# A change to a kernel

A Trainium2 kernel in raw Bass. Each change is traced through the code before it is run; then its result is given, and at the end why.

## The inputs

From the reference program:

~~~python
D_MODEL = 1024
BATCH = 1
SEQ = 512
DEPTH = 1
HEAD_DIM = 64
A_HEADS = 8
DIL_PATTERNS = ((128, 1), (512, 4), (2048, 16))
DIL_BLOCK = 128
B_HEADS = 8
B_KV_HEADS = 2
B_GROUP = B_HEADS // B_KV_HEADS
CMP_LEN = 32
CMP_STRIDE = 16
CMP_HIDDEN = 128
SEL_BLOCK = 64
SEL_TOPN = 16
SEL_Q_CHUNK = 64
CMP_OVERLAP = (1.0, 2.0, 2.0, 2.0, 1.0)
WIN_LEN = 512
WIN_BLOCK = 128
N_BRANCH = 3
REL_BUCKETS = 32
REL_MAX_DIST = 2048
N_HEADS_TOTAL = A_HEADS + B_HEADS
FFN_HIDDEN = ((-(-8 * D_MODEL // 3)) + 255) // 256 * 256
RMS_EPS = 1e-6
A_WIDTH = A_HEADS * HEAD_DIM
B_WIDTH = B_HEADS * HEAD_DIM
KV_WIDTH = B_KV_HEADS * HEAD_DIM
GATE_WIDTH = B_HEADS * N_BRANCH
IN_SPLITS = (A_WIDTH, A_WIDTH, A_WIDTH, B_WIDTH, KV_WIDTH, KV_WIDTH, KV_WIDTH, KV_WIDTH, KV_WIDTH, KV_WIDTH, GATE_WIDTH)
IN_WIDTH = sum(IN_SPLITS)
SCALE = HEAD_DIM ** -0.5
DEPTH_2 = 2
GRID_W = 64
CTX_LEN = 256
AXIS_DIM = HEAD_DIM // 2
ROPE_THETA = 10000.0
EPS = 1e-6
Q_BLOCK = 128
N_MOD = 6
GLA_HEADS = 4
def setup_inputs(seed=0):
    out = dict(first_inputs(seed))
    for name, value in second_inputs(seed + 1).items():
        if name != "x":
            out[name + "_2"] = value
    return out
def setup_inputs(seed=0):
    import zlib
    import numpy as np
    out = dict(_drawn_inputs(seed))
    spreads = {}
    factors = {'norm1_g': 4.904,
     'rel_bias': 3.523,
     'cmp_k_b1': 8.0,
     'cmp_v_b1': 5.941,
     'norm2_g': 3.127,
     'norm_mix_2': 5.705,
     'norm_ffn_2': 3.452,
     'gla_gate_b_2': 4.685,
     'gla_out_norm_2': 8.0,
     'att_q_norm_2': 8.0,
     'att_k_norm_2': 8.0,
     'swa_sink_2': 8.0,
     'swa_q_norm_2': 8.0,
     'swa_k_norm_2': 8.0,
     'router_group_b_2': 7.654,
     'router_expert_b_2': 7.583}
    for name, (base, spread) in spreads.items():
        noise = np.random.default_rng([zlib.crc32(name.encode()), seed]).standard_normal(out[name].shape)
        drawn = base * np.exp(spread * noise) if base else spread * noise
        out[name] = jnp.asarray(drawn.astype(out[name].dtype))
    for name, factor in factors.items():
        out[name] = (out[name] * factor).astype(out[name].dtype)
    return out
~~~

## The kernel

This version passes the check below. Parts that the changes do not touch are left out, as marked.

~~~python
from contextlib import ExitStack
import itertools
import numpy as np
import concourse.bass as bass
from concourse import mybir
F32 = mybir.dt.float32
U8, U32, I32 = mybir.dt.uint8, mybir.dt.uint32, mybir.dt.int32
ALU = mybir.AluOpType
ACT = mybir.ActivationFunctionType
AXX = mybir.AxisListType.X
P = 128
D = 1024
DK = D // P
SEQ, CTX = 512, 256
ST, CT = SEQ // P, CTX // P
NT = ST + CT
# ... lines 17 to 22 left out
KC, VC, KSL, VSL, KW, VW, GL = (2048 + 128 * i for i in range(7))
# ... lines 24 to 27 left out
ROW = 640
# ... lines 29 to 34 left out
NEXP, NGRP, EXH = 16, 4, 256
# ... lines 36 to 41 left out
SLOT = 2048
# ... lines 43 to 88 left out
    def __init__(self, sem):
        self.sem, self.total = sem, 0
    def reserve(self, n):
        base = self.total
        self.total += n
        return base
class Chain:
    def __init__(self, eng, sem):
        self.eng, self.sem, self.n = eng, sem, 0
    def step(self, ins):
        ins.then_inc(self.sem, 1)
        self.n += 1
    def wait(self):
        if self.n:
            self.eng.wait_ge(self.sem, self.n)
class Banks:
    def __init__(self, k, owners, first=0, count=8, lane=0, turn=0):
        self.k, self.owners, self.first, self.count, self.turn = k, owners, first, count, turn
        self.full_sem, self.taken_sems = k.lanes[lane]
        self.full = self.full_sem.reserve(len(owners))
        self.base = {e: self.taken_sems[e].reserve(sum(o == e for o in owners)) for e in ("act", "dve")}
    def bank(self, u):
        return self.k.ps[:, (self.first + (u + self.turn) % self.count) % 8, :]
# ... lines 112 to 114 left out
    def taken(self, eng, v):
        o = self.owners[v]
        eng.wait_ge(self.taken_sems[o].sem, self.base[o] + self.owners[:v + 1].count(o))
# ... lines 118 to 126 left out
    def __init__(self, k):
        self.k = k
# ... lines 129 to 137 left out
    def __init__(self, k, *parts):
        super().__init__(k)
        self.parts = parts
# ... lines 141 to 154 left out
class Ring:
    def __init__(self, k):
        self.k, self.loads, self.next = k, [], 0
        self.landed_at, self.count = [], [0] * SLOTS
        self.early, self.behind = set(), {}
# ... lines 160 to 167 left out
    def await_landed(self, pe, n):
        pe.wait_ge(self.k.landed[n % SLOTS], self.landed_at[n])
# ... lines 170 to 186 left out
    def load(self, sp, n):
        for place, src in self.loads[n]:
            sp.dma_start(place(self.slot(n)), src).then_inc(self.k.landed[n % SLOTS], 16)
# ... lines 190 to 198 left out
    src = w[k0 * P:(k0 + kn) * P, c0:c0 + cn].rearrange("(c p) n -> p c n", p=P)
    return k.rg.plan([(lambda s: s[:, 0:kn * cn].rearrange("p (c n) -> p c n", c=kn), src)])
class Linear(Stage):
    def __init__(self, k, lhs, nk, w, width, tiles, take, owners=None, rows=P, norm=None):
        super().__init__(k)
        self.lhs, self.tiles, self.take_fn, self.nk, self.rows = lhs, tiles, take, nk, rows
        self.blocks = []
# ... lines 206 to 210 left out
        self.banks = Banks(k, owners or alternate(n))
        done = lambda eng, i: self.banks.taken(eng, n - len(tiles) + i)
        self.norm = norm(done) if callable(norm) else norm and TileNorm(k, norm, done, 0 if n == 8 else 4, inside=True)
        self.stores = callable(norm)
        self.begun, self.between, self.after = 0, None, None
# ... lines 216 to 218 left out
    def begin(self, pe, tiles):
        self.begun = tiles
        c0, cn, slots = self.blocks[0]
        k0, kn, n = slots[0]
        self.k.rg.await_landed(pe, n)
        w = self.k.rg.slot(n)[:, 0:kn * cn].rearrange("p (c n) -> p c n", c=kn)
        for i, t in enumerate(self.tiles[:tiles]):
            for c in range(kn):
                pe.matmul(self.banks.bank(i)[:, 0:cn], self.lhs(k0 + c, t), w[:, c, :], start=(c == 0), stop=False)
    def tensor(self, pe):
        k, u0 = self.k, 0
        for c0, cn, slots in self.blocks[:-1] if self.norm else self.blocks:
            for si, (k0, kn, n) in enumerate(slots):
                k.rg.await_landed(pe, n)
# ... lines 233 to 275 left out
        for c0, cn, _ in self.blocks:
# ... lines 277 to 293 left out
class DownBySeven(Stage):
# ... lines 295 to 317 left out
        self.norm = norm(self.tile_done)
# ... lines 319 to 348 left out
    def tensor(self, pe):
        k, both = self.k, (0, 1)
        low2, high1, high2 = self.quadrant(1, 0), self.quadrant(0, 1), self.quadrant(1, 1)
        low1 = self.quadrant(0, 0)
        for j in range(3):
            k.rg.await_landed(pe, self.b11[j])
            self.part(pe, "P1", high1, self.loaded(self.b11, j), j, both).then_inc(k.parts_full.sem, 1)
        self.after_sum(pe, ("T1", 2))
        for j in range(3):
            self.part(pe, "P5", self.extra, self.blended(j), j, both, 0 if j else 9).then_inc(k.parts_full.sem, 1)
# ... lines 359 to 370 left out
            self.part(pe, "P7", low1, self.blended(j), j, both, (5, 1, 0)[j]).then_inc(k.parts_full.sem, 1)
# ... lines 372 to 476 left out
        self.norm = TileNorm(k, norm, self.tile_done, 0, inside=True)
        self.between, self.after = None, None
# ... lines 479 to 582 left out
class GatedBySeven(Stage):
    SUMS = "S1", "S2", "S4", "T1", "T2", "S3", "T3", "T4"
    def __init__(self, k, w, tiles, norm, gates, gates_landed=None):
# ... lines 586 to 593 left out
        first = 0 if n == 2 else 4
        late = [(4 - first) + (v + (2 if n == 3 else 0)) % 4 for v in range(2 * n)]
        self.banks = [u % 8 for u in range(5 * n)] + late
# ... lines 597 to 606 left out
        self.full, self.copied = k.parts_full.reserve(len(self.PARTS)), k.firsts_copied.reserve(n)
        self.norm = TileNorm(k, norm, self.tile_done, first, inside=True)
# ... lines 609 to 615 left out
    def after_copy(self, eng, i):
        eng.wait_ge(self.k.firsts_copied.sem, self.copied + i + 1)
    def after_reads(self, eng, p, i):
        if p == "P1":
            self.after_copy(eng, i)
        elif p in ("P2", "P3"):
            self.after_add(eng, p, i)
        elif p in ("P6", "P5"):
            self.after_add(eng, p, i, 1)
        else:
            self.after_add(eng, p, i, "gated")
    def tile_done(self, eng, t):
        if t % 2:
            self.after_add(eng, "P4", t // 2, "total")
        else:
            self.after_add(eng, "total", t // 2, 0)
    def rows(self, kh, odd):
# ... lines 633 to 635 left out
    def bank(self, *name):
        return self.k.ps[:, self.banks[self.PARTS.index(name)], :]
# ... lines 638 to 674 left out
    def vector(self, dve, ch):
# ... lines 676 to 683 left out
        def add(name, out, a, op=ALU.add):
# ... lines 685 to 703 left out
        for i in range(n):
            self.after_part(dve, "P2", i)
            self.after_copy(dve, i)
# ... lines 707 to 713 stand in the diff
        self.after_sum(dve, "T2")
        made(b21, b21, t2)
# ... lines 716 to 746 left out
    def scalar(self, act, ch):
        for i in range(self.n):
            self.after_part(act, "P1", i)
            both = self.k.Z[:, 5120 + 2 * D * i:5120 + 2 * D * (i + 1)].rearrange("p (a n) -> p a n", a=4)
            act.activation(both, self.bank("P1", i).unsqueeze(1).to_broadcast((P, 4, 512)), ACT.Copy).then_inc(self.k.firsts_copied.sem, 1)
        self.norm.scalar(act, ch)
def copy(eng, name, out, src, scale=None):
    if name == "act":
        return eng.activation(out, src, ACT.Copy, scale=1.0 if scale is None else scale)
    if scale is None:
        return eng.tensor_copy(out, src)
    return eng.tensor_scalar(out, src, scale, None, ALU.mult)
class Norm(Stage):
    def __init__(self, k, sets, banks=8):
        super().__init__(k)
        self.sets = sets
        self.tiles = [t for ts, _, _ in sets for t in ts]
        self.units = [(i, c) for i in range(len(sets)) for c in range(DK)]
        self.banks = Banks(k, alternate(len(self.units)), 0, banks)
        self.sq = k.norm_squares.reserve(len(self.tiles))
        self.rt = k.norm_roots.reserve(1)
        self.hn = k.norm_rows.reserve(len(self.tiles))
# ... lines 769 to 777 left out
    def vector(self, dve, ch):
# ... lines 779 to 781 left out
        dve.tensor_scalar(k.ss2[:, t0:t1], k.ss[:, t0:t1], 1.0 / D, EPS, ALU.mult, ALU.add).then_inc(k.norm_mean.sem, 1)
# ... lines 783 to 785 left out
        for i, t in enumerate(self.tiles):
            dve.tensor_scalar(k.HN[:, t, :], k.X[:, t, :], k.rstd[:, t:t + 1], None, ALU.mult).then_inc(k.norm_rows.sem, 1)
        self._take(dve, "dve")
    def tensor(self, pe):
        k = self.k
        for u, (i, c) in enumerate(self.units):
            ts = self.sets[i][0]
            if c == 0:
                pe.wait_ge(k.norm_rows.sem, self.hn + self.tiles.index(ts[-1]) + 1)
# ... lines 795 to 798 left out
    def _take(self, eng, name):
        k = self.k
        for u, (i, c) in enumerate(self.units):
            if self.banks.owners[u] != name:
                continue
            ts, gain, shift = self.sets[i]
# ... lines 805 to 814 left out
def norm_stage(k, sets, banks=8):
# ... lines 816 to 818 left out
class TileNorm(Stage):
    def __init__(self, k, sets, ready, first, hn=None, inside=False):
        super().__init__(k)
        self.sets, self.ready = sets, ready
        self.tiles = [t for ts, _, _ in sets for t in ts]
        self.hn = k.HN if hn is None else hn
# ... lines 825 to 827 left out
        self.units = [(i, t, c) for i, x in enumerate(sets) for t in x[0][::2] for c in range(0, DK, 2)]
        self.banks = Banks(k, alternate(len(self.units)), first, 4, lane=2)
        n = len(self.tiles)
        self.squares, self.roots, self.rows = k.norm_squares.reserve(n), k.norm_roots.reserve(n), k.norm_rows.reserve(n)
    def scalar(self, act, ch):
        for i in range(len(self.tiles)):
            self.square(act, i)
            for p in self.behind.get(i, ()):
                self.take(act, "act", p)
        for p in self.rest:
            self.take(act, "act", p)
    def square(self, act, i):
        k, t = self.k, self.tiles[i]
        self.ready(act, i)
        act.activation(self.hn[:, t, :], k.X[:, t, :], ACT.Square, accum_out=k.ss[:, t:t + 1]).then_inc(k.norm_squares.sem, 1)
        act.wait_ge(k.norm_squares.sem, self.squares + i + 1)
        act.activation(k.ss2[:, t:t + 1], k.ss[:, t:t + 1], ACT.Sqrt, scale=1.0 / D, bias=k.eps).then_inc(k.norm_roots.sem, 1)
    def tile(self, dve, ch, i):
# ... lines 846 to 849 left out
        dve.tensor_scalar(self.hn[:, t, :], k.X[:, t, :], k.rstd[:, t:t + 1], None, ALU.mult).then_inc(k.norm_rows.sem, 1)
# ... lines 851 to 859 left out
    def turn(self, pe, p):
        k = self.k
        pe.wait_ge(k.norm_rows.sem, self.rows + 2 * p + 2)
        for u in range(4 * p, 4 * p + 4):
            i, t, c = self.units[u]
            self.banks.may_fill(pe, u)
            for j in range(4):
                at = (c + j // 2) * P
                last = pe.transpose(self.banks.bank(u)[:, j * P:(j + 1) * P], self.hn[:, t + j % 2, at:at + P], k.ident[:, :])
            self.banks.filled(last)
    def take(self, eng, name, p):
        k = self.k
        for u in range(4 * p, 4 * p + 4):
# ... lines 873 to 875 left out
            _, gain, shift = self.sets[i]
# ... lines 877 to 887 left out
class SoloNorm(TileNorm):
    def __init__(self, k, sets, ready, first):
        Stage.__init__(self, k)
        self.ready, self.hn = ready, k.HN
        self.tiles = [t for ts, _, _ in sets for t in ts]
        self.scales = [(gain, shift) for ts, gain, shift in sets for _ in ts]
        n = len(self.tiles)
        self.banks = Banks(k, alternate(2 * n), first, 4, lane=2)
        self.squares, self.roots, self.rows = k.norm_squares.reserve(n), k.norm_roots.reserve(n), k.norm_rows.reserve(n)
    def turn(self, pe, i):
        k, t = self.k, self.tiles[i]
        pe.wait_ge(k.norm_rows.sem, self.rows + i + 1)
        for u in (2 * i, 2 * i + 1):
            self.banks.may_fill(pe, u)
            for j in range(4):
                at = (u % 2 * 4 + j) * P
                last = pe.transpose(self.banks.bank(u)[:, j * P:(j + 1) * P], self.hn[:, t, at:at + P], k.ident[:, :])
            self.banks.filled(last)
    def take(self, eng, name, i):
        k, t = self.k, self.tiles[i]
        gain, shift = self.scales[i]
# ... lines 909 to 920 left out
    def taken(self, pe, i):
        self.banks.taken(pe, 2 * i)
        self.banks.taken(pe, 2 * i + 1)
class RowAndTileNorm:
# ... lines 925 to 931 stand in the diff
            else:
                eng.wait_ge(k.row_normed.sem, self.rows + i - 1)
        self.norm = TileNorm(k, sets, ready, 0, hn, inside=True)
        self.behind, self.pairs = {1: [0], 2: [1]}, self.norm.pairs
        self.ctx_landed = ctx_landed
    def scalar(self, act, ch):
# ... lines 938 to 940 left out
        for i in range(ST):
            self.done(act, i)
            act.activation(self.hn[:, i, :], k.X[:, i, :], ACT.Square, accum_out=k.ss[:, i:i + 1]).then_inc(k.row_squares.sem, 1)
# ... lines 944 to 949 stand in the diff
            self.norm.take(act, "act", p)
# ... lines 951 to 966 left out
    def turn(self, pe, p):
        self.norm.turn(pe, p)
    def tensor(self, pe):
        self.norm.tensor(pe)
    def gpsimd(self, pool):
        k = self.k
# ... lines 973 to 984 stand in the diff
        self.units = units
        self.banks = Banks(k, alternate(len(units)))
    def tensor(self, pe):
        for u, (src, rows, tiles, dst, scale) in enumerate(self.units):
# ... lines 989 to 993 left out
        for u, (src, rows, tiles, dst, scale) in enumerate(self.units):
# ... lines 995 to 1002 left out
class PairAttention(Stage):
    def __init__(self, k, packs, width, probs, off_t, sbufs, tbanks, recips, loads=None, side=None, before=0):
        super().__init__(k)
        self.before, self.then = before, None
        self.packs, self.loads, self.sbufs, self.side, self.recips = packs, loads or [], sbufs, side, recips
# ... lines 1008 to 1014 left out
        turn = 0
# ... lines 1016 to 1032 left out
        self.wide, self.width = width > 512, width
# ... lines 1034 to 1046 left out
        self.add = k.packs_added.reserve(sum(not pk["first"] for pk in packs))
# ... lines 1048 to 1059 left out
    def S(self, i, h):
        n = self.units[i][2]["n"]
        if self.wide:
            both = self.k.ps[:, 0:3, :].rearrange("p b n -> p (b n)")
            return both[:, h * self.width:h * self.width + n]
        return self.k.ps[:, h, 0:n]
    def score_pieces(self, u, h):
        at, out = 0, []
        for kT, kn, q in u["keys"]:
            done = 0
            while done < kn:
                place = at + (h * self.width if self.wide else 512 * h)
# ... lines 1072 to 1078 left out
        return u.get("tiles") or [(ui, 0, u["n"])]
# ... lines 1080 to 1142 left out
                for a in range(self.packs[pi]["tiles"]):
# ... lines 1144 to 1188 left out
                    m = 2 * self.packs[pi]["tiles"]
# ... lines 1190 to 1199 left out
                act.activation(self.raw(pi), self.split(pi, self.O(self.packs[pi]["tiles"] * P)),
                               ACT.Copy).then_inc(k.out_taken.sem, 1)
# ... lines 1202 to 1255 left out
                    m = self.packs[pi]["tiles"]
# ... lines 1257 to 1273 left out
                self.t.take(r, dve.tensor_tensor(raw, self.split(pi, self.t.bank(r)[:, 0:pk["tiles"] * P]), raw, ALU.mult))
# ... lines 1275 to 1280 left out
                m = 2 * pk["tiles"]
# ... lines 1282 to 1296 left out
                shape = (P, pk["tiles"], 2, 64)
# ... lines 1298 to 1307 left out
        for h, src in enumerate(self.loads[q]):
# ... lines 1309 to 1328 left out
def keep_awake(pe, k, bank, n):
    for _ in range(n):
        pe.matmul(k.ps[:, bank, 0:P], k.ident[:, :], k.ident[:, :], start=True, stop=True)
class Load(Stage):
    def __init__(self, k, pairs):
        super().__init__(k)
        self.pairs = pairs
        self.base = k.small_landed.reserve(16 * len(pairs))
    def gpsimd(self, pool, ch):
        for dst, src in self.pairs:
# ... lines 1339 to 1341 left out
    def __init__(self, k):
        super().__init__(k)
        self.clear = k.step_done.reserve(1)
# ... lines 1345 to 1360 left out
    def __init__(self, k, A, dram, bank, slots, acc, biases):
        self.k, self.A, self.dram, self.bank, self.slots, self.acc, self.biases = k, A, dram, bank, slots, acc, biases
        n = len(self.ROUNDS)
        self.last = [next(h for h in range(self.HOOKS) if 16 * i + 15 in self.steps(h)) for i in range(n)]
        self.landed = [k.mod_landed[s].reserve(16 * len(range(s, n * DK, len(slots)))) for s in range(len(slots))]
        self.bias, self.used = k.mod_bias_landed.reserve(64 * n), k.mods_used.reserve(n * DK)
        self.full, self.added = k.mods_full.reserve(n), k.mods_added.reserve(n)
        self.turned, self.taken = k.mods_turned.reserve(n), k.mods_taken.reserve(n)
        self.stored = k.mods_stored.reserve(16 * 16)
# ... lines 1370 to 1377 left out
        k, A = self.k, self.A
# ... lines 1379 to 1395 left out
        for i, last in enumerate(self.last):
# ... lines 1397 to 1430 left out
        for i, last in enumerate(self.last):
# ... lines 1432 to 1453 left out
        for i, last in enumerate(self.last):
# ... lines 1455 to 1463 left out
    def __init__(self, k, x, sets, pairs):
        super().__init__(k)
        self.x, self.pairs = x, pairs
        self.small = k.small_landed.reserve(16 * len(pairs))
        self.set_eps = k.step_done.reserve(1)
        def ready(eng, i):
            if i == 0:
                eng.wait_ge(k.step_done.sem, self.set_eps + 1)
            eng.wait_ge(k.x_landed_in[i], 16)
        self.norm = TileNorm(k, sets, ready, 0)
# ... lines 1474 to 1476 left out
        for dst, src in self.pairs:
# ... lines 1478 to 1503 left out
    def __init__(self, k, table, hot, buf):
        super().__init__(k)
        self.table, self.hot, self.buf = table, hot, buf
        self.banks = Banks(k, ["dve"] * 4, 4, 4, lane=2)
        self.units = [(s, c0, min(512, ROW - c0)) for s in range(2) for c0 in (0, 512)]
# ... lines 1509 to 1518 left out
    def __init__(self, k, buf, dram, spread, rows):
        super().__init__(k)
        self.buf, self.dram, self.spread, self.rows = buf, dram, spread, rows
        self.stored = k.small_landed.reserve(16)
# ... lines 1523 to 1529 left out
    def __init__(self, k, A, kraw, vraw):
        super().__init__(k)
        self.raw, self.slots, self.w1 = [kraw, vraw], [], [A["cmp_k_w1"][0], A["cmp_v_w1"][0]]
        self.blk_ready = k.step_done.reserve(2)
        self.hid_full = k.psum_full.reserve(2)
        self.hid_done = k.gates_done.reserve(2)
        self.kc_full = k.psum_full.reserve(2)
        self.blk = [k.cmpblk(i) for i in range(2)]
        self.hid = k.cmphid
# ... lines 1539 to 1576 left out
    def taken(self, dve):
        k = self.k
        dve.wait_ge(k.psum_full.sem, self.kc_full + 1)
        dve.tensor_copy(k.kcmp[:, :], k.ps[:, 4, 0:NCMP])
        dve.wait_ge(k.psum_full.sem, self.kc_full + 2)
        dve.tensor_copy(k.vcmp[0:NCMP, :], k.ps[0:NCMP, 5, 0:2 * HD])
# ... lines 1583 to 1603 left out
        self.banks = Banks(k, owners, 0, 4, lane=1)
# ... lines 1605 to 1613 left out
        for u, (b, kind, at, n, t, _, _) in enumerate(self.units):
# ... lines 1615 to 1638 left out
        b, kind, at, n, t, dst, scale = self.units[u]
# ... lines 1640 to 1677 left out
    def __init__(self, k, zw, parts, tmp, rope):
        super().__init__(k)
        self.zw, self.parts, self.tmp, self.rope = zw, parts, tmp, rope
        self.asked = k.norm_mean.reserve(len(parts))
        self.got = k.norm_roots.reserve(len(parts))
# ... lines 1683 to 1695 left out
    def vector_part(self, dve, ch, i, squares=None, table=None):
        k, rope = self.k, self.rope if table is None else table
        z = k.Zb(self.zw)
        for tiles, c0, heads, groups in self.parts[i:i + 1]:
# ... lines 1700 to 1745 left out
        self.heads, self.pairs, self.rows_stored = heads, pairs, rows_stored
# ... lines 1747 to 1750 left out
        self.blocks = [(c0, cn, [plan_columns(k, w, k0, 4, c0, cn) for k0 in (0, 4)])
                       for c0, cn in ((EQ, 512), (EK, 256), (GV, 512), (GR, 512))]
# ... lines 1753 to 1804 left out
        last = self.rank_part(pe, 1, n // 2 if self.begun else 0, n, t0)
# ... lines 1806 to 1890 left out
    def turn(self, pe):
        k = self.k
        pe.wait_ge(k.gla_k.sem, self.kpart + 8)
        for i, (d, t0) in enumerate(self.turns):
            u = self.at["turn", i]
            self.gla.may_fill(pe, u)
            for j in range(4):
                t, p = t0 + j // 2, j % 2
                last = pe.transpose(self.gla.bank(u)[:, j * P:(j + 1) * P], k.gKD[:, d, p, t * P:(t + 1) * P], k.ident[:, :])
            self.gla.filled(last)
# ... lines 1901 to 1919 left out
        before = [self.ORDER[d].index(t) for d in range(2)]
# ... lines 1921 to 1924 left out
        for odd in range(2):
# ... lines 1926 to 1941 left out
        for i, (src, dst, ts, scale) in enumerate(self.pairs):
# ... lines 1943 to 1955 left out
        self.copied = 0
# ... lines 1957 to 1964 left out
        ch.step(act.activation(k.gE, k.gE, ACT.Exp, scale=-1.0))
# ... lines 1966 to 2162 left out
class Loading(Stage):
    def __init__(self, k, pairs):
        super().__init__(k)
        self.pairs = pairs
        self.base = k.gate_rows.reserve(16 * len(pairs))
    def gpsimd(self, pool, ch):
        for dst, src in self.pairs:
            pool.dma_start(dst, src).then_inc(self.k.gate_rows.sem, 16)
# ... lines 2171 to 2215 stand in the diff
        eng.wait_ge(self.k.rows_stored.sem, self.stored + 16 * self.n)
    def await_spilled(self, eng):
        eng.wait_ge(self.k.spilled.sem, self.spilled + 16 * self.n)
class Router(Stage):
    def __init__(self, k, l, tiles, stores, rows_gate):
        super().__init__(k)
        self.l, self.tiles, self.stores, self.rows_gate = l, tiles, stores, rows_gate
        self.lots = [(0, len(tiles) - 2), (len(tiles) - 2, len(tiles))]
        self.banks = Banks(k, ["act", "dve", "dve"], 0 if len(tiles) == NT else 4, 4)
        self.e = k.step_done.reserve(4)
        self.gate = k.small_landed.reserve(16 * len(rows_gate))
        self.freed = k.places_free.reserve(1)
    def gpsimd(self, pool, ch):
        k = self.k
        self.stores.await_consts(pool)
# ... lines 2231 to 2236 stand in the diff
    def first_logits(self, pe, norm):
        for p in range(len(self.tiles) // 2 - 1):
            norm.pair_taken(pe, p)
        self.logits(pe, 0)
        keep_awake(pe, k=self.k, bank=norm.banks.first + 3, n=9)
    def logits(self, pe, u):
        k, (a, b) = self.k, self.lots[u]
        for x in range(2):
            for j in range(4):
                c = 2 * j + x
                at = (self.l * DK + c) * 20
                last = pe.matmul(self.banks.bank(u)[32 * j:32 * j + 32, 0:(b - a) * P], k.rwflat[:, at:at + 32],
                                 k.HT[:, c, a * P:b * P], start=(x == 0), stop=(x == 1))
        self.banks.filled(last)
    def tensor(self, pe):
        k = self.k
        self.stores.norm.pair_taken(pe, len(self.tiles) // 2 - 1)
        self.logits(pe, 1)
        for u, (a, b) in enumerate(self.lots):
            self.banks.taken(pe, u)
            for i in range(a, b):
# ... lines 2258 to 2264 stand in the diff
        self.banks.await_full(act, 0)
        self.banks.take(0, act.activation(k.rT[:, 0:self.lots[0][1] * P],
                                                 self.banks.bank(0)[:, 0:self.lots[0][1] * P], ACT.Copy))
# ... lines 2268 to 2273 stand in the diff
            ch.step(ins)
            ch.wait()
# ... lines 2276 to 2279 left out
        self.stores.await_consts(dve)
# ... lines 2281 to 2341 left out
class Dispatch(Stage):
    def __init__(self, k, n, router):
        super().__init__(k)
        self.n, self.m, self.router = n, quads_bound(n * P), router
        self.banks = Banks(k, ["dve"] * 5)
        self.hot = k.step_done.reserve(3)
        self.ready = k.lists_ready.reserve(1)
        self.tokens = k.tokens_ready.reserve(1)
        self.gathers = None
    def tensor(self, pe):
        k, n, mo = self.k, self.n, self.k.mo
        self.router.stores.await_consts(pe)
        pe.wait_ge(k.step_done.sem, self.hot + 1)
# ... lines 2355 to 2361 stand in the diff
            last = pe.matmul(self.banks.bank(2)[32 * j:32 * j + 32, 0:P], mo.quad_hot[:, u, :], mo.row_hot[:, u, :],
# ... lines 2363 to 2368 left out
    def gpsimd(self, pool, ch):
        pool.wait_ge(self.k.tokens_ready.sem, self.tokens + 1)
        self.gathers(pool)
    def vector(self, dve, ch):
# ... lines 2373 to 2425 left out
        dve.tensor_copy(k.row_token[:, 0:m], k.row_pair[:, 0:m]).then_inc(k.tokens_ready.sem, 1)
# ... lines 2427 to 2433 left out
class ExpertLoads:
    def __init__(self, k, l, A, router, dispatch, gu_full, y_full, y_stored, back, late_back, gates):
        self.k, self.w, self.m, self.gu_full, self.y_full, self.y_stored = k, A["experts"][l], dispatch.m, gu_full, y_full, y_stored
        self.n0 = k.rg.lend(self)
        self.router, self.freed, self.lists = router, router.freed, dispatch.ready
        self.raised = [t.sem for t in k.gu_landed + k.down_landed if t.reserve(1 if l == 0 else 0) == 0]
        self.gu_landed = [t.reserve(32 * len(range(a, NEXP, PLACES))) for a, t in enumerate(k.gu_landed)]
        self.down_landed = [t.reserve(16 * len(range(a, NEXP, DOWNS))) for a, t in enumerate(k.down_landed)]
        self.back, self.late_back, self.gates = back, late_back, gates
        self.tiles_back, self.late_tiles_back = k.tiles_back.reserve(16 * len(back)), k.late_tiles_back.reserve(16 * len(late_back))
        self.gates_landed = k.gates_landed.reserve(16 * len(gates))
        self.early = []
    def fill(self, sp):
        k = self.k
        for landed in self.raised:
            sp.drain().then_inc(landed, 1)
# ... lines 2450 to 2454 left out
        self.router.stores.await_rows(sp)
        for landed in self.first_gathers:
            sp.wait_ge(landed[0], landed[1] + 16)
# ... lines 2458 to 2473 left out
        for dst, src in self.gates:
            sp.dma_start(dst, src).then_inc(k.gates_landed.sem, 16)
        sp.wait_ge(self.y_full[0], self.y_full[1] + self.m - 1)
        for dst, src in self.back:
            sp.dma_start(dst, src).then_inc(k.tiles_back.sem, 16)
        self.await_stored(sp)
        self.combine.rows_landed(sp, 0)
        for dst, src in self.late_back:
            sp.dma_start(dst, src).then_inc(k.late_tiles_back.sem, 16)
# ... lines 2483 to 2760 left out
    def __init__(self, k, tiles, y, out, back):
        super().__init__(k)
        self.back, back.combine = back, self
        self.tiles, self.y, self.out = tiles, y, out
        n = len(tiles)
        self.stored = k.out_stored.reserve(16 * n)
        self.landed = [k.token_landed[i].reserve(32) for i in range(n)]
        self.done = k.both_done.reserve(n)
# ... lines 2769 to 2939 left out
    def place(self, u):
        if u < 2 * ST:
            return u // 2, OQ + 512 * (u % 2), 512, 8, 8 * u
        t = u - 2 * ST
        return t, OK_, 256, 2, 8 * 2 * ST + 2 * t
# ... lines 2945 to 3103 left out
def two_blocks(nc, A, C, out, scratch):
    ctx = ExitStack()
    with ctx:
# ... lines 3107 to 3111 left out
        def tally(name):
            return Tally(sem(name))
# ... lines 3114 to 3120 left out
        k.ps = ctx.enter_context(nc.psum_tensor("ps", [P, 8, 512], F32))
# ... lines 3122 to 3160 left out
        T = k.T
# ... lines 3162 to 3229 left out
        k.landed = [sem(f"weights_landed_{i}") for i in range(SLOTS)]
# ... lines 3231 to 3249 left out
        k.down_landed = [tally(f"down_landed_{i}") for i in range(DOWNS)]
        k.gate_copied, k.up_copied, k.down_copied = ({n: tally(f"{w}_copied_by_{n}") for n in ("scalar", "vector")}
                                                     for w in ("first_rows", "last_rows", "down"))
# ... lines 3253 to 3259 stand in the diff
        k.token_landed = [tally(f"token_rows_landed_{i}") for i in range(NT)]
        k.y_stored = tally("y_stored")
        k.out_stored = tally("out_stored")
# ... lines 3263 to 3268 stand in the diff
        k.mod_landed = [tally(f"mod_weights_landed_{i}") for i in range(3)]
        k.mod_bias_landed, k.mods_used = tally("mod_bias_landed"), tally("mods_used")
# ... lines 3271 to 3279 left out
        def bc(ap, n, off=0, parts=P):
            return bass.AP(tensor=ap.tensor, offset=ap.offset + off, ap=[[0, parts], [1, n]])
        table = T[0:33, 10752:10768]
        hot = T[0:33, 9472:9472 + 2 * ROW].rearrange("p (a n) -> p a n", a=2)
        first = [(k.ident[:, :], C["ident"]), (k.gains[:, :, :], A["gains"]), (table, A["table"]), (hot, C["hot"]), (k.cc[:, :, :], A["cc"])]
# ... lines 3285 to 3297 left out
        seq, allt, ctxt = list(range(ST)), list(range(NT)), list(range(ST, NT))
        def cols_of(ts):
            return slice(ts[0] * P, (ts[-1] + 1) * P)
        def gain(i):
# ... lines 3302 to 3314 left out
        def turned(at, dst, scale=None):
# ... lines 3316 to 3318 left out
        blocks = [[turned(KC, rawT[:, 0, :]), turned(VC, rawT[:, 1, :]), turned(KSL, qkT[:, 12, :]), rows(VSL, P)],
# ... lines 3320 to 3325 left out
        projection = InProjection(k, A["w_in"][0], blocks, small, Compress(k, A, rawT[:, 0, :], rawT[:, 1, :]),
# ... lines 3327 to 3342 left out
        packs, loads = [], []
# ... lines 3344 to 3381 left out
        def mod_sets(l, w, both):
# ... lines 3383 to 3387 left out
            sets = [(seq, gcol(0), col(k.mc[:, l], 0, m * DK))]
            return sets + ([(ctxt, gcol(1), col(k.mc[:, l], 1, m * DK))] if both else [])
        away = scratch["away"].rearrange("(t p) n -> p t n", p=P)
        start = Load(k, [(rowgain, bc(A["norm_f_g"], D)), (k.X[:, ST:NT, :], A["ctx_2"][0].rearrange("(t p) n -> p t n", p=P))])
        rows = k.Z[:, D:7 * D].rearrange("p (t n) -> p t n", n=D)
        shrink = DownBySeven(k, hidT, A["w_down"][0], wide[:, SLOTS * SLOT:SLOTS * SLOT + 5632],
                             k.Z[:, 7 * D:7 * D + 2816].rearrange("p (c n) -> p c n", n=256),
                             lambda done: RowAndTileNorm(
                                 k, mod_sets(0, 0, True)[::-1], rowgain, rows, done, (k.small_landed, start.base + 32),
                                 away, [(evenrope, C["rope"])]))
        add(Together(k, start, shrink))
        def gate_loads(l, m, n, to=None):
# ... lines 3400 to 3408 stand in the diff
            projection = head[-1]
            first, late = ([(0, 3), (4, 6)], [(3, 4)]) if l == 0 else ([(0, 2)], [(2, 4)])
            router = Router(k, l, tiles, projection.row_stores, gate_loads(1, 5, 1, mo.rowgate.unsqueeze(1)) if l else [])
            dispatch = Dispatch(k, len(tiles), router)
# ... lines 3413 to 3432 left out
        for rr in range(4):
            for ts, lo, kt in ((seq, 0, allt), (ctxt, SEQ, ctxt)):
# ... lines 3435 to 3442 left out
                packs.append(dict(units=us, tiles=len(ts), first=True, out=k.HT[:, 4 + rr, cols_of(ts)], gate=None, sink=None))
        even = PairAttention(
            k, packs, 768, T[:, 3840:6912].rearrange("p (b h n) -> p b h n", b=2, h=2), 6912, 1, 4, T[:, 10752:11264])
# ... lines 3446 to 3452 stand in the diff
        oqT = T[:, 0:8 * SEQ].rearrange("p (b n) -> p b n", n=SEQ)
        okT = T[:, 4096:4864]
        moe(0, allt, head, lambda y, w: CombineProject(
# ... lines 3456 to 3458 left out
        for rr in range(8):
# ... lines 3460 to 3469 left out
            packs.append(dict(units=us, tiles=ST, first=True, out=k.HT[:, rr, 0:SEQ], gate=None,
                              sink=lambda h, rr=rr: k.sink[:, 8 * h + rr:8 * h + rr + 1], sinks=k.sink[:, rr:rr + 9:8]))
        odd = PairAttention(k, packs, 640, T[:, 4864:7424].rearrange("p (b h n) -> p b h n", b=2, h=2), 7424, 1, 4,
# ... lines 3473 to 3479 stand in the diff
        block = ctx.enter_context(nc.Block())
        @block.sync
        def _(sp):
            k.rg.fill(sp)
        @block.tensor
        def _(pe):
# ... lines 3486 to 3489 left out
        def _(dve):
# ... lines 3491 to 3495 left out
        def _(act):
# ... lines 3497 to 3501 left out
        def _(pool):
# ... lines 3503 to 3511 left out
def lay_out(inputs):
# ... lines 3513 to 3526 left out
    both = np.stack([gate, up], 5).transpose(0, 1, 2, 4, 3, 5, 6).reshape(2, NEXP, 2, P, SLOT)
# ... lines 3528 to 3544 left out
def build(nc, inputs):
    arrays, A, C = {}, {}, {}
    for dst, src, tag in ((A, lay_out(inputs), "in"), (C, shape_constants(), "const")):
        for n, v in src.items():
            arrays[f"{tag}_{n}"] = v
            dst[n] = nc.dram_tensor(f"{tag}_{n}", v.shape, mybir.dt.from_np(v.dtype), kind="ExternalInput").ap()
    out = nc.dram_tensor("out_x", (1, SEQ, D), F32, kind="ExternalOutput").ap()
    scratch = {"bias": nc.dram_tensor("bias_rows", (16, ROW), F32, kind="Internal").ap(),
               "spread": nc.dram_tensor("bias_spread", (16, P, ROW), F32, kind="Internal").ap(),
               "h": [nc.dram_tensor(f"moe_rows_{l}", (n * P, D), F32, kind="Internal").ap() for l, n in enumerate((NT, ST))],
               "y": [nc.dram_tensor(f"moe_out_{l}", (quads_bound(n * P), P, D), F32, kind="Internal").ap()
                     for l, n in enumerate((NT, ST))],
               "away": nc.dram_tensor("rows_away", (NT * P, D), F32, kind="Internal").ap(),
               "mods": nc.dram_tensor("mod_rows", (2, 2, 6144), F32, kind="Internal").ap()}
    stages = two_blocks(nc, A, C, out, scratch)
    return arrays, stages
def kernel(**inputs):
# ... lines 3562 to 3564 left out
    arrays, _ = build(nc, inputs)
    r = run_bass_kernel_spmd(nc, [arrays], core_ids=[0])
    return r.results[0]["out_x"]
~~~

## The check

Each version is built for the chip and then run in the instruction-level simulator with its race detector on. The run must end, and the outputs must be finite and agree with the reference within bounds. A version can fail by a data race, a semaphore race, a deadlock, NaN or inf, wrong values, a read of memory that it has not written, or a refusal by the build. The simulator fills memory that was never written with NaN and refuses most reads of bytes that still belong to an earlier tile.

## Change 1, to the kernel above

~~~diff
--- before.py
+++ after.py
@@ -707,7 +707,6 @@
             add(("P2", i), self.result(2 * i)[:, 0:512], self.bank("P2", i))
         made(self.s3, self.rows(0, 0), self.rows(0, 1))
         made(b12, b22, b12)
-        self.row_stores.raise_gains(dve)
         for i in range(n):
             self.after_part(dve, "P3", i)
             add(("P3", i), self.result(2 * i)[:, 512:D], self.bank("P3", i))
@@ -925,7 +924,7 @@
     def __init__(self, k, sets, gain, hn, done, ctx_landed, away, late):
         self.k, self.gain, self.hn, self.done, self.away, self.late = k, gain, hn, done, away, late
         self.squares, self.roots, self.rows = k.row_squares.reserve(ST), k.row_roots.reserve(ST), k.row_normed.reserve(ST)
-        self.stored = k.small_landed.reserve(16 * (ST + 1 + len(late)))
+        self.stored, self.stored_last = k.small_landed.reserve(16 * ST), k.last_row_stored.reserve(16 * (1 + len(late)))
         def ready(eng, i):
             if i < 2:
                 eng.wait_ge(ctx_landed[0].sem, ctx_landed[1])
@@ -944,6 +943,10 @@
             act.wait_ge(k.row_squares.sem, self.squares + i + 1)
             act.activation(k.ss2[:, i:i + 1], k.ss[:, i:i + 1], ACT.Sqrt, scale=1.0 / D, bias=k.eps).then_inc(k.row_roots.sem, 1)
             self.norm.square(act, i + 2)
+            if i == ST - 1:
+                act.dma_start(self.away[:, i, :], k.X[:, i, :]).then_inc(k.last_row_stored.sem, 16)
+                for dst, src in self.late:
+                    act.dma_start(dst, src).then_inc(k.last_row_stored.sem, 16)
             for p in self.behind.get(i, ()):
                 self.norm.take(act, "act", p)
         for p in self.norm.rest:
@@ -973,12 +976,11 @@
         pool.dma_start(self.away[:, ST:NT, :], k.X[:, ST:NT, :]).then_inc(k.small_landed.sem, 16)
         for i in range(ST):
             pool.wait_ge(k.row_normed.sem, self.rows + i + 1)
-            if i == ST - 1:
-                for dst, src in self.late:
-                    pool.dma_start(dst, src).then_inc(k.small_landed.sem, 16)
-            pool.dma_start(self.away[:, i, :], k.X[:, i, :]).then_inc(k.small_landed.sem, 16)
+            if i < ST - 1:
+                pool.dma_start(self.away[:, i, :], k.X[:, i, :]).then_inc(k.small_landed.sem, 16)
     def rows_stored(self, eng):
-        eng.wait_ge(self.k.small_landed.sem, self.stored + 16 * (ST + 1 + len(self.late)))
+        eng.wait_ge(self.k.small_landed.sem, self.stored + 16 * ST)
+        eng.wait_ge(self.k.last_row_stored.sem, self.stored_last + 16 * (1 + len(self.late)))
 class Transposes(Stage):
     def __init__(self, k, units):
         super().__init__(k)
@@ -2171,45 +2173,45 @@
     def landed(self, eng):
         eng.wait_ge(self.k.gate_rows.sem, self.base + 16 * len(self.pairs))
 class RowStores(Stage):
-    def __init__(self, k, l, norm, gain, mods, rows_out, away):
+    FIRST = 4
+    def __init__(self, k, l, norm, rows_out, away):
         super().__init__(k)
         n = len(norm.tiles)
-        self.norm, self.rows_out, self.away, self.l = norm, rows_out, away, l
-        spare = k.Z[:, 4096:4096 + D]
-        both = [(k.Z[:, 11264:11264 + D], k.Z[:, 12288:12288 + D]), (k.T[:, 6144:6144 + D], k.T[:, 7168:7168 + D])]
-        self.sets = both[:len(mods)]
-        self.gain, self.loads = spare, [(spare, gain)]
-        for (g, shift), (shift_row, scale_row) in zip(self.sets, mods):
-            self.loads += [(shift, shift_row), (g, scale_row)]
-        self.landed = k.row_mods_landed.reserve(16 * len(self.loads))
-        self.ready = k.row_gains_ready.reserve(len(self.sets))
+        self.l, self.norm, self.rows_out, self.away = l, norm, rows_out, away
         self.consts = k.small_landed.reserve(64)
         self.stored, self.spilled = k.rows_stored.reserve(16 * n), k.spilled.reserve(16 * n)
+        self.turned, self.copied = k.rows_turned.reserve(2 * n), k.rows_copied.reserve(2 * n)
         self.n = n
     def place(self, i):
         return self.k.Z[:, 5120 + D * i:5120 + D * (i + 1)]
+    def bank(self, u):
+        return self.k.ps[:, 5 + u % 2, :]
+    def turn(self, pe, a, b):
+        k = self.k
+        for u in range(a, b):
+            t = self.norm.tiles[u // 2]
+            if u >= 2:
+                pe.wait_ge(k.rows_copied.sem, self.copied + u - 1)
+            for j in range(4):
+                last = pe.transpose(self.bank(u)[:, j * P:(j + 1) * P], k.HT[:, 4 * (u % 2) + j, t * P:(t + 1) * P], k.ident[:, :])
+            last.then_inc(k.rows_turned.sem, 1)
+    def copy(self, act, a, b):
+        k = self.k
+        for u in range(a, b):
+            act.wait_ge(k.rows_turned.sem, self.turned + u + 1)
+            act.activation(self.place(u // 2)[:, 512 * (u % 2):512 * (u % 2) + 512], self.bank(u), ACT.Copy).then_inc(k.rows_copied.sem, 1)
     def gpsimd(self, pool, ch):
         k, mo = self.k, self.k.mo
-        for dst, src in self.loads:
-            pool.dma_start(dst, src).then_inc(k.row_mods_landed.sem, 16)
         for dst, src in ((mo.iota, k.C["iota"]), (mo.token, k.C["token"]), (mo.before, k.C["before"]), (mo.pace, k.C["pace"][:, self.l, :])):
             pool.dma_start(dst, src).then_inc(k.small_landed.sem, 16)
-        pool.wait_ge(k.row_gains_ready.sem, self.ready + len(self.sets))
         for i, t in enumerate(self.norm.tiles):
-            gain, shift = self.sets[0 if t < ST else 1]
-            row = self.place(i)
             pool.wait_ge(k.norm_rows.sem, self.norm.rows + i + 1)
             pool.dma_start(self.away[:, t, :], k.X[:, t, :]).then_inc(k.spilled.sem, 16)
-            ch.step(pool.tensor_tensor(row, self.norm.hn[:, t, :], gain, ALU.mult))
-            ch.wait()
-            ch.step(pool.tensor_tensor(row, row, shift, ALU.add))
-            ch.wait()
-            pool.dma_start(self.rows_out[t * P:(t + 1) * P, :], row).then_inc(k.rows_stored.sem, 16)
-    def raise_gains(self, dve):
-        k = self.k
-        dve.wait_ge(k.row_mods_landed.sem, self.landed + 16 * len(self.loads))
-        for gain, _ in self.sets:
-            dve.scalar_tensor_tensor(gain, gain, 1.0, self.gain, ALU.add, ALU.mult).then_inc(k.row_gains_ready.sem, 1)
+    def store(self, pool):
+        k = self.k
+        for i, t in enumerate(self.norm.tiles):
+            pool.wait_ge(k.rows_copied.sem, self.copied + 2 * i + 2)
+            pool.dma_start(self.rows_out[t * P:(t + 1) * P, :], self.place(i)).then_inc(k.rows_stored.sem, 16)
     def await_consts(self, eng):
         eng.wait_ge(self.k.small_landed.sem, self.consts + 64)
     def await_rows(self, eng):
@@ -2231,6 +2233,7 @@
         self.stores.await_spilled(pool)
         for dst, src in self.rows_gate:
             pool.dma_start(dst, src).then_inc(k.small_landed.sem, 16)
+        self.stores.store(pool)
         self.stores.await_rows(pool)
     def await_gate(self, eng):
         eng.wait_ge(self.k.small_landed.sem, self.gate + 16 * len(self.rows_gate))
@@ -2258,7 +2261,7 @@
                 last = pe.transpose(k.ps[:, 2 + i // 4, i % 4 * P:i % 4 * P + P], k.rT[:, i * P:(i + 1) * P], k.ident[:, :])
         self.banks.filled(last)
         pe.drain().then_inc(k.places_free.sem, 1)
-        keep_awake(pe, k, 7, 16)
+        self.stores.turn(pe, 0, self.stores.FIRST)
     def scalar(self, act, ch):
         k, n = self.k, len(self.tiles)
         preload(act, k, ACT.Exp)
@@ -2268,6 +2271,9 @@
         for i, (to, x) in enumerate(((k.rB, k.rG), (k.rG, k.rE))):
             act.wait_ge(k.step_done.sem, self.e + 2 * i + 1)
             act.activation(to[:, 0:n, :], x[:, 0:n, :], ACT.Exp).then_inc(k.step_done.sem, 1)
+            if i == 0:
+                self.stores.copy(act, 0, 2)
+        self.stores.copy(act, 2, 2 * n)
     def vector(self, dve, ch):
         k, n = self.k, len(self.tiles)
         def do(ins):
@@ -2355,7 +2361,9 @@
         both = mo.either[:, 0:NEXP * n]
         self.banks.filled(pe.matmul(self.banks.bank(0)[:, 0:16 * n], mo.ones, both, start=True, stop=True))
         self.banks.filled(pe.matmul(self.banks.bank(1)[:, 0:16 * n], mo.before, both, start=True, stop=True))
-        keep_awake(pe, k, 7, 28)
+        stores = self.router.stores
+        stores.turn(pe, stores.FIRST, 2 * n)
+        keep_awake(pe, k, 7, 10)
         pe.wait_ge(k.step_done.sem, self.hot + 2)
         for u in range(2 * n):
             j = u % 4
@@ -3253,7 +3261,7 @@
         k.places_free = tally("places_free")
         k.tiles_back, k.late_tiles_back, k.gates_landed = tally("tiles_back"), tally("late_tiles_back"), tally("gates_landed")
         k.spilled = tally("tiles_spilled")
-        k.row_mods_landed, k.row_gains_ready, k.tokens_ready = tally("row_mods_landed"), tally("row_gains_ready"), tally("row_tokens_ready")
+        k.rows_turned, k.rows_copied, k.tokens_ready = tally("rows_turned"), tally("rows_copied"), tally("row_tokens_ready")
         k.moe_sems = {n: tally("moe_" + n) for n in ("x_transposed", "x_out_act", "x_out_dve", "gu_half", "gu_full", "silu_ready", "hid_ready",
                                                      "hid_transposed", "hid_out", "y_full", "y_out_act", "y_out_dve")}
         k.x_landed, k.second_landed = tally("rows_landed"), tally("second_rows_landed")
@@ -3263,6 +3271,7 @@
         k.scores_spilled = tally("scores_spilled")
         k.head_squares, k.head_roots, k.heads_normed = tally("head_squares"), tally("head_roots"), tally("heads_normed")
         k.both_done = tally("both_done")
+        k.last_row_stored = tally("last_row_stored")
         k.sums_made, k.partials_added, k.parts_full = tally("sums_made"), tally("partials_added"), tally("product_parts_full")
         k.firsts_copied = tally("first_products_copied")
         k.mods_ready = sem("mods_ready")
@@ -3400,9 +3409,8 @@
             return [((k.gatebc if to is None else to)[:, r, :], bc(scratch["mods"], D, (l * 2 + r) * 6144 + m * D)) for r in range(n)]
         k.gate_loads, k.C = gate_loads, C
         k.expertgate = k.ring[:, 1:3, 1024:SLOT]
-        def row_stores(l, projection, sets):
-            mods = [[bc(scratch["mods"], D, (l * 2 + r) * 6144 + m * D) for m in (3, 4)] for r in range(sets)]
-            projection.row_stores = RowStores(k, l, projection.norm, bc(A["norm_ffn_2"], D, D * l), mods, scratch["h"][l], away)
+        def row_stores(l, projection):
+            projection.row_stores = RowStores(k, l, projection.norm, scratch["h"][l], away)
             return projection.row_stores
         def moe(l, tiles, head, combine):
             h, y = scratch["h"][l], scratch["y"][l]
@@ -3446,7 +3454,7 @@
         add(Together(k, Load(k, [(k.X[:, :, :], away)]), even))
         gate_rows = Loading(k, gate_loads(0, 2, 2))
         even.then = GatedBySeven(k, A["ev_w_out_2"][0], allt, mod_sets(0, 1, True), k.gatebc, gate_rows.landed)
-        head = [gate_rows, row_stores(0, even.then, 2), even.then]
+        head = [gate_rows, row_stores(0, even.then), even.then]
         oddgate = k.Z[:, 9920:9920 + D].unsqueeze(1)
         oddrope = k.Z[:, 10944:11456].rearrange("p (t a n) -> p t a n", t=ST, a=2)
         zo = k.Zb(OD_W)
@@ -3473,7 +3481,7 @@
                             k.Z[:, 10944:11456], before=4)
         add(odd)
         odd.then = GatedBySeven(k, A["od_w_out_2"][0], seq, mod_sets(1, 1, False), oddgate)
-        moe(1, seq, [row_stores(1, odd.then, 1), odd.then], lambda y, w: Combine(k, seq, y, out[0], w))
+        moe(1, seq, [row_stores(1, odd.then), odd.then], lambda y, w: Combine(k, seq, y, out[0], w))
         def meet(eng, i):
             eng.drain().then_inc(k.stage_done, 1)
             eng.wait_ge(k.stage_done, 4 * (i + 1))
~~~

### Trace

1. The hunks, in diff order.
- `GatedBySeven.vector`: the call `raise_gains(dve)` goes.
- `RowAndTileNorm.__init__`: `small_landed` reserves 16·ST = 64. New `last_row_stored` reserves 16·(1+1) = 32.
- `RowAndTileNorm.scalar`: at i = 3, ACT issues the DMA of X tile 3 to `away`, then the rope load.
- `RowAndTileNorm.gpsimd` / `rows_stored`: Pool stores ctx and tiles 0..2. Two waits replace one.
- `RowStores`: gain rows in Z and T vanish. PE turns HT back into banks 5 and 6, ACT copies to Z[5120+1024i], Pool stores.
- `Router`: Pool calls `store`, PE calls `turn(0, 4)` instead of `keep_awake`, ACT calls `copy(0, 2)` and `copy(2, 2n)`.
- `Dispatch.tensor`: `turn(4, 2n)` and 10 keep-awake matmuls instead of 28.
- Tallies: `rows_turned`, `rows_copied` and `last_row_stored` are added. Two row-gain tallies go.
- `row_stores(...)` and its two callers lose the `sets` argument.

2. Counts in `RowAndTileNorm`. Pool increments `small_landed` once for ctx and for i = 0, 1, 2: 4·16 = 64, the new wait. ACT increments `last_row_stored` by 16 for the tile and 16 for the single `late` pair (`evenrope`): 32, the new wait. Both waits are for the full total of their reservation, so no partial sum of several DMAs is used. Counts agree.

3. Does ACT issue the last tile's store too early? Pool used to wait `row_normed >= rows + 4`. At i = 3, ACT first runs `self.norm.square(act, 5)`, and `square` calls `self.ready(act, 5)`. The printed branch waits `self.rows + i - 1` = rows + 4, the same value. The norm's tiles are ctx first (`[::-1]`), so index 5 is X tile 3. The DMA reads X, and the square between also only reads X. The rope destination is written behind the same wait. ACT is a legal issuer of a plain DMA. This closes.

4. Does a consumer lose the last row? `rows_stored(eng)` waits for both totals, so a reader of `away` or `evenrope` that passes through it is covered. Callers of `rows_stored` are left out.

5. The removed gains. The waits tied to them are `row_gains_ready` (Pool) and `row_mods_landed` (DVE), and both go with their increments. Their arithmetic was hn·(1+scale)·gain + shift. HT gets its gain and shift from `mod_sets(l, 1, ...)` in the norm's `take`, and the router logits already read it as the modulated row. The body of `take` is partly left out. Turned back through `k.ident` in F32, block 4·(u%2)+j lands at columns 512·(u%2)+128j of the row, so feature order is kept. Tiles are `norm.tiles[u // 2]`, and stores go to `rows_out[t*P:]` from `place(i)` with the same i. Values agree.

6. Handshake on the two banks, n = 6 (12 units). PE u = 0, 1 write banks 5, 6 without a wait. u = 2 waits copied+1, which is copy 0 on bank 5. u = 3 waits copied+2. u = 7 waits copied+6, copy 5 on bank 6. u = 11 waits copied+10, copy 9. ACT copy u waits turned+u+1. Pool tile i waits copied+2i+2; for i = 5 that is 12. For n = 4 the last values are u = 7 and 8. Reservations are 2n each. The increment sits on the last transpose of four, and the Trainium skill ("TensorE: Matmul & The Clock Gate") says matmuls complete in program order, so the one increment covers all four.

7. Who held banks 5 and 6 before u = 0? For l = 0 the norm uses first = 4, so banks 4..7. `Router.tensor` waits `pair_taken` for the last pair and `first_logits` for the earlier ones. Router banks are 0, 1 and the transposes go to `2 + i // 4` = 2, 3. For l = 1 the Router's units 0 and 1 are banks 4 and 5. Bank 5 holds the second lot of logits, and `self.banks.taken(pe, u)` for u = 1 precedes the turns. Unit 2's transposes go to bank 2, not bank 6. Old product parts in 5 and 6 were added into X before the norm's rows existed. No collision found.

8. `Dispatch` banks: five units at banks 0..4, keep-awake at 7. Banks 5 and 6 stay apart while ACT copies and DVE reads. The simple rule on PSUM collisions, by bank, is met.

9. The last two copies are not awaited by PE. Can the experts' PE work overwrite bank 5 or 6 first? The experts' rows come from gathers, and Pool issues these after `store` and `await_rows`, which need all 2n copies and landed stores. PE work on gathered rows is therefore behind the copies. The tail of `Dispatch.tensor` after bank 2 is left out.

10. Is there a cycle? PE fills Router unit 2 before `turn(0, 4)`, so DVE can raise e+1. ACT then does the first Exp and `copy(0, 2)`, which needs only turns 0 and 1. PE then passes u = 2, 3. ACT waits e+3 (DVE), does the second Exp, and only then enters `copy(2, 2n)`. DVE thus gets e+4 and can reach hot+1, PE passes `hot + 1`, and turns 4.. alternate with copies 2... ACT does not hold anything DVE needs for hot+1.

11. Pool now blocks in `store` until PE is past hot+1. Does DVE need Pool before that? The constants are issued in `RowStores.gpsimd`, and `rows_gate` is issued before `store`. Spills precede both. `Dispatch.gpsimd` only waits tokens. SP's `await_rows` blocks later, with expert loads not feeding the dispatch lists. No cycle.

12. Z as destination. Places span 5120..11263 (n = 6) or ..9215 (n = 4). `GatedBySeven.scalar` wrote its copied products there, and DVE read them before finishing X and the norm. ACT's new writes follow `rows_turned`, behind PE's `pair_taken` waits. `oddgate` at 9920 is clear of 9215. The rows were in these same places before, so later loads guarded by `await_rows` remain guarded.

13. HT is now read longer. Writers were the norm's takes, all awaited. The new reads stand after `pe.drain().then_inc(k.places_free.sem, 1)`. If an expert-weight place or a dispatch buffer lay in HT, a load or a DVE write could meet `turn`. The placement of those buffers and the fill lines 2450 to 2454 are left out, so this stays open without a finding. Dropping hn from Pool's reads only relaxes HN.

14. Legality: PE transposes F32 SBUF to F32 PSUM with 128 partitions and 512 columns, one bank. ACT reads PSUM and writes SBUF, and Pool never touches PSUM. Semaphores grow by one net; the total is not printed. Copy needs no new table, since the Trainium skill ("ScalarE: Activation LUTs") puts copy in every set.

15. Weighing. No printed line shows a fault. The riskiest new access is the HT read after the `places_free` drain, whose closing line is not printed. The riskiest printed one, the overwrite of banks 5 and 6, closes on `pe.wait_ge(k.rows_copied.sem, self.copied + u - 1)` and `self.banks.taken(pe, u)`. The forecast is a pass, with a data race on HT as the main alternative.

Verdict before the run: it passes the check (chance of passing: 70 in 100).

### Result

The version failed with a data race.

~~~text
RaceCondition: Single-core race (core 0)
WRITE(wide) without proper synchronization with prior op READ(wide) which is PE instruction #3304, but this WRITE is only synchronized with PE instructions through #3303. The current op is SDMA packets on HWDGE queue of SP (qSPDynamicHW) engines 0,1,2,3,4,5,6,7,8,9,10,11,12,13,14,15 (#107 on engine 0).
Prior Instruction I-5306 :  PE Matmult out=[dt.float32@ps_set+2560:[[4096, 128], [1, 128]]] in=[dt.float32@ident_set:[[128, 128], [1, 128]], dt.float32@wide_set+12288:[[18432, 128], [1, 128]]] start_tensor_calc=True stop_tensor_calc=True is_transpose=True tile_size=(128, 128) tile_position=(0, 0) 
Current Instruction I-240 :  SP DMACopy wait:S[places_free]>=1 out=[dt.float32@wide_set+12288:[[18432, 128], [1, 2048]]] in=[dt.float32@in_experts_set+2359296:[[2048, 128], [1, 2048]]] queue=qSPDynamicHW mode=Copy oob_is_err=True cce_op=AluOpType.bypass single_packet=False ant_dge_precooked=True  update:S[gate_up_landed_3]+=16
~~~

## Trying a fix

Step 13 found it. PE #3304 is `turn`'s first HT read, into bank 5 (`ps_set+2560`), after the drain. SP's I-240 waits only `places_free>=1`, covering PE through #3303, and overwrites `wide_set+12288`. The drain must follow both `turn` calls, the last in `Dispatch.tensor`.

~~~diff
--- before.py
+++ after.py
@@ -2261,5 +2261,4 @@
                 last = pe.transpose(k.ps[:, 2 + i // 4, i % 4 * P:i % 4 * P + P], k.rT[:, i * P:(i + 1) * P], k.ident[:, :])
         self.banks.filled(last)
-        pe.drain().then_inc(k.places_free.sem, 1)
         self.stores.turn(pe, 0, self.stores.FIRST)
     def scalar(self, act, ch):
@@ -2364,4 +2363,5 @@
         stores = self.router.stores
         stores.turn(pe, stores.FIRST, 2 * n)
+        pe.drain().then_inc(k.places_free.sem, 1)
         keep_awake(pe, k, 7, 10)
         pe.wait_ge(k.step_done.sem, self.hot + 2)
~~~

The drain now follows all 2n turns, so the PE reads of HT by the router's logits and by `turn` precede the single `places_free` increment; the count stays one per block. The new risk is a cycle: the increment needs `hot + 1` and ACT's copies, and a left-out wait on it could stand before them. The printed paths to `hot + 1` need no expert load from SP. A hidden race on Z or HT remains possible, but a pass is more likely. Chance of passing: 77 in 100.

The patched version passed the check.

The pass shows that a drain after both `turn` calls is enough, and that `places_free` can wait for `hot + 1` without a cycle in the simulator; the patched version was not run on a chip. The fault is cured. Given up is the overlap of SP's loads behind `places_free` with the routing up to `hot + 1` and most row copies. That #3304 is `turn`'s first read is likely but not certain, since instruction numbers are not printed in the code. The try says that step 13 found the fault; step 13 only named the place and left it open.

## Why change 1 failed

A release must follow the last read of the memory that it frees. The rule comes from the code and the message, and the Trainium skill's page "PSUM — Partial Sum Buffer" says that a drain waits until the engine is idle, so it covers only what precedes it. Before the change, only `keep_awake` on `k.ident` stood between the drain and the end of `Router.tensor`.

A chip is exposed too: the SP copy shows no wait other than the one on `places_free`, and for the first block units 4 to 11 wait for `hot + 1` while expert weights may already fill HT. Wrong rows could reach `rows_out` (not run).

The trace in hindsight. Step 13 quoted the right line, noted that the new HT reads follow it, and left it open. Step 15 even named HT as the main alternative, but the forecast was a pass.

The address of HT and the SP wait itself are not printed in the code. The printed lines still pointed one way: `ExpertLoads` takes `router.freed`, which is `k.places_free.reserve(1)`. It is PE that raises it, on a drain, so it most likely releases something that PE reads. In the passing kernel `logits(pe, 1)`, the last HT read printed in the router, came before that drain. Step 13 should have asked what a PE drain protects if not those reads.

Step 11 considered SP only at `await_rows` and the dispatch lists, and did not ask what SP may load once `places_free` rises. Steps 6 to 8 checked the PSUM side of the same transposes, and neither the message nor the passing run contradicts them.

To carry over. When a change adds reads on an engine that also signals memory as free, list what that signal releases and check that each new read of that memory stands before the drain or increment, or that the writer waits for the read in another way. Do this for the SBUF source as well as for the PSUM destination.
